# A change to a kernel

A Trainium2 kernel in Tile. Each change is traced through the code before it is run; then its result is given, and at the end why.

## The inputs

From the reference program:

~~~python
D_MODEL = 1024
BATCH = 1
SEQ = 1024
DEPTH = 1
EPS = 1e-6
A_HEAD_DIM = 64
A_HEADS_PER_GROUP = 4
A_GROUPS = ((128, 1), (512, 4), (2048, 16))
A_HEADS = A_HEADS_PER_GROUP * len(A_GROUPS)
A_WIDTH = A_HEADS * A_HEAD_DIM
A_OUT = A_HEADS_PER_GROUP * A_HEAD_DIM
A_ROT_DIM = A_HEAD_DIM // 4
A_ROPE_THETA = 500000.0
B_HEADS = 8
B_NOPE = 64
B_ROPE = 32
B_QK = B_NOPE + B_ROPE
B_V = 64
B_Q_RANK = 512
B_KV_RANK = 256
B_ROPE_THETA = 10000.0
B_BLOCK = 128
B_OUT = B_HEADS * B_V
D_FF = 4 * D_MODEL
IN_A = 3 * A_WIDTH
IN_B = B_Q_RANK + B_KV_RANK + B_ROPE
IN_G = 2 * D_MODEL
IN_TOTAL = IN_A + IN_B + IN_G
kernel_name = "hybrid_dilated_swa_mla_block"
_drawn_inputs = setup_inputs
def setup_inputs(seed: int = 0) -> dict:
    key = jax.random.key(seed)
    ks = jax.random.split(key, 18)
    f = jnp.float32
    def w(k, shape):
        return jax.random.normal(k, shape, f) * (shape[0] ** -0.5)
    def gain(k, n):
        return 1.0 + 0.05 * jax.random.normal(k, (n,), f)
    return {
        "x": jax.random.normal(ks[0], (BATCH, SEQ, D_MODEL), f),
        "norm_mix_pre": gain(ks[1], D_MODEL),
        "w_in": w(ks[2], (D_MODEL, IN_TOTAL)),
        "b_gate": 0.02 * jax.random.normal(ks[3], (IN_G,), f),
        "mla_q_norm": gain(ks[4], B_Q_RANK),
        "mla_w_uq": w(ks[5], (B_Q_RANK, B_HEADS * B_QK)),
        "mla_kv_norm": gain(ks[6], B_KV_RANK),
        "mla_w_ukv": w(ks[7], (B_KV_RANK, B_HEADS * (B_NOPE + B_V))),
        "w_o_a": w(ks[8], (A_OUT, D_MODEL)),
        "w_o_b": w(ks[9], (B_OUT, D_MODEL)),
        "w_out": w(ks[10], (D_MODEL, D_MODEL)),
        "norm_mix_post": gain(ks[11], D_MODEL),
        "norm_mlp_pre": gain(ks[12], D_MODEL),
        "w_ff1": w(ks[13], (D_MODEL, D_FF)),
        "w_ff2": w(ks[14], (D_FF, D_MODEL)),
        "norm_mlp_post": gain(ks[15], D_MODEL),
    }
def setup_inputs(seed=0):
    import zlib
    import numpy as np
    out = dict(_drawn_inputs(seed))
    spreads = {}
    factors = {'b_gate': 8.0}
    for name, (base, spread) in spreads.items():
        noise = np.random.default_rng([zlib.crc32(name.encode()), seed]).standard_normal(out[name].shape)
        drawn = base * np.exp(spread * noise) if base else spread * noise
        out[name] = __import__('jax').numpy.asarray(drawn.astype(out[name].dtype))
    for name, factor in factors.items():
        out[name] = (out[name] * factor).astype(out[name].dtype)
    return out
~~~

## The kernel

This version passes the check below. Parts that the changes do not touch are left out, as marked.

~~~python
from contextlib import ExitStack
from itertools import chain
import numpy as np
import concourse.bass as bass
import concourse.tile as tile
from concourse import mybir
from concourse.masks import make_identity
from concourse._compat import with_exitstack
F32 = mybir.dt.float32
F32R = mybir.dt.float32r
AF = mybir.ActivationFunctionType
ALU = mybir.AluOpType
AX = mybir.AxisListType
P = 128
S = 1024
D = 1024
KT = D // P
TT = S // P
# ... lines 19 to 24 left out
QR, KVR, ROPE = 512, 256, 32
BH, BQK, BV = 8, 96, 64
# ... lines 27 to 49 left out
def tile_hybrid_block(ctx: ExitStack, tc: tile.TileContext, a: dict):
    nc = tc.nc
    V, C, G, PE, SP = nc.vector, nc.scalar, nc.gpsimd, nc.tensor, nc.sync
    def pool(stack, name, side="left", **kw):
        return stack.enter_context(tc.tile_pool(name=name, bufs=1, side=side, reuse_waits="tile", **kw))
    def psum_pool(stack, name):
        return stack.enter_context(tc.tile_pool(name=name, bufs=1, space=bass.MemoryType.PSUM, reuse_waits="tile"))
    ctx.enter_context(tc.manual_schedule())
    const = pool(ctx, "const")
    dram = ctx.enter_context(tc.tile_pool(name="dram", bufs=1, space=bass.MemoryType.DRAM))
# ... lines 60 to 67 left out
    def bank(name, tag="n", bufs=None):
        return ps[0].tile([P, 512], F32, tag=tag, name=name, bufs=bufs or nbank[tag])
    def split(hi, lo, src, sub=None):
        C.copy(hi, src)
        (sub or V).tensor_sub(lo, src, f32(hi))
    def mm3(out, lhs, rhs, first, last):
        (lh, ll), (rh, rl) = lhs, rhs
        PE.matmul(out, lh, rh, start=first, stop=False)
        PE.matmul(out, lh, rl, start=False, stop=False)
        PE.matmul(out, ll, rh, start=False, stop=last)
    class Seven:
# ... lines 79 to 92 left out
        def times(self, out, u, name, b, first, last, cols=None):
            wh, wl = self.ops.pop((name, u)) if cols is None or cols[1] == 512 else self.ops[name, u]
            for k in range(4):
                c = slice(k * P, (k + 1) * P)
                bh, bl = self.b[b](k)
                if cols:
                    bh, bl = [x[:, slice(*cols)] for x in (bh, bl)]
                PE.matmul(out, wh[:, c], bh, start=first and k == 0, stop=False, skip_group_check=True)
                PE.matmul(out, wh[:, c], bl, start=False, stop=False, skip_group_check=True)
                PE.matmul(out, wl[:, c], bh, start=False, stop=k == 3, skip_group_check=True)
        def p1(self, u):
            z = bank("ps_z1", "n", self.n1)
            self.times(z, u, "a11", "b11", True, True)
            self.s1[u] = [z]
        def keep1(self, u):
            self.s1[u].append(self.work())
            C.copy(self.s1[u][1], self.s1[u][0])
        def p2(self, u):
            self.times(self.s1[u][0], u, "a12", "b21", False, True)
        def sums(self, u, new=None, eng=None):
            a11, _, a21, a22 = self.blocks(u)
# ... lines 114 to 121 left out
        def all_parts(self, u, x):
            if x:
                self.take(u, "a11", self.raw[u, 0][:, :512])
            s1, s2 = self.sums(u)
            yield
            self.sum_parts(u, s1, s2)
            yield
            if x:
                self.take(u, "a12", self.raw[u, 0][:, 512:])
            yield from self.late_parts(u, s2)
        def late_parts(self, u, s2, *eng):
# ... lines 133 to 136 left out
            yield
            self.take(u, "s3", s3, *eng)
            self.take(u, "s4", s4)
            yield
            self.take(u, "a22", a22)
            yield
        def unit(self, u, x, late=False):
# ... lines 144 to 147 left out
            zc, zb = bank("ps_zc", "b" if late else "c", self.nz), bank("ps_zb", "b", self.nz)
            if late:
                self.times(zc[:, :384], u, "s1", "t1", True, True, (0, 384))
# ... lines 151 to 153 left out
            yield
            if late:
                self.times(zc[:, 384:], u, "s1", "t1", False, True, (384, 512))
            else:
                self.times(zc, u, "s1", "t1", True, True)
# ... lines 159 to 163 left out
            yield
# ... lines 165 to 167 left out
            yield
            self.times(zc, u, "s4", "b22", False, True)
            V.tensor_add(u2, u2, zc)
            self.rest(u, 0, 1, u2)
            yield
# ... lines 173 to 175 left out
            yield
    HD = KT // 2
    gpre = const.tile([P, KT], F32, name="gpre")
    SP.dma_start(gpre, a["g_pre"])
    ident = const.tile([P, P], F32, name="ident")
    make_identity(nc, ident)
    mhalf = const.tile([P, TT], F32, name="mhalf")
    G.memset(mhalf, 0.5)
    C.activation(mhalf, mhalf, AF.Copy, scale=-1.0)
# ... lines 185 to 190 left out
    rq = const.tile([P, TT], F32, name="rq")
    r1 = const.tile([P, TT], F32, name="r1")
    r2 = const.tile([P, TT], F32, name="r2")
    kpe = const.tile([P, TT, ROPE], F32, name="kpe")
    def rsqrt(out, v):
        G.tensor_tensor(out, v, mhalf[:, :v.shape[1]], op=ALU.pow)
    vd = dram.tile([S, 6 * 192], F32, name="vd")
    rx = [dram.tile([192, S], F32, name=f"rx{i}") for i in range(2)]
    nx = dram.tile([1152, S], F32, name="nx")
    lat = [dram.tile([P, S], F32, name=f"lat{i}") for i in range(6)]
    st_oA, st_oB = ExitStack(), ExitStack()
    oA_pool = pool(st_oA, "oA", "right")
    oA = oA_pool.tile([P, 2, S], F32, name="oA")
    oA4 = [oA[:, i, c:c + 512] for i in range(2) for c in (0, 512)]
    st_x = ExitStack()
    X = {}
    def open_x(*names):
# ... lines 208 to 214 stand in the diff
    ptS = pool(st_p, "ptS")
    pwk = pool(st_p, "pwk")
    pop = pool(st_p, "pop")
    st_0 = ExitStack()
    p0 = pool(st_0, "p0", "right")
    xrow = [p0.tile([P, D], F32, name=f"xrow{t}") for t in range(TT)]
    rbc = p0.tile([P, 2, 512], F32, name="rbc")
    vos = oA.rearrange("p k t -> p (k t)")
    G.memset(vos[:, :1728], 1.0)
    def fetch_p(src):
        raw = praw.tile([P, 1024], F32, tag="raw", name="raw_p", bufs=4)[:, :src.shape[-1]]
        SP.dma_start(raw, src)
        return raw
    def op_p(src, sub=G):
        n = src.shape[-1]
        hi, lo = [pop.tile([P, 512], F32R, tag="op", name="op_p", bufs=17)[:, :n] for _ in range(2)]
        split(hi, lo, src, sub)
        return hi, lo
    def work_p():
        return oA4.pop() if last_unit else pwk.tile([P, 512], F32, tag="wk", name="wk", bufs=16)
    def tmp_p():
        return ptS.tile([P, 512], F32, tag="tS", name="tS_p", bufs=8)
    halves = [slice(0, 512), slice(512, S)]
# ... lines 238 to 243 left out
    def parts_v(i, m, eng=G):
        n = NV[i]
        raw = wv.pop((i, m))
        return [op_p(raw[:, c:c + n], e) for c, e in ((0, eng), (n, G))]
    row = lambda t: SP.dma_start(xrow[t], a["x"][t * P:(t + 1) * P, :])
    for k in range(KT):
        xraw.append([work_p() for _ in halves])
        for j, h in enumerate(halves):
            SP.dma_start(xraw[k][j], a["xT"][k * P:(k + 1) * P, h])
# ... lines 253 to 259 left out
    SP.dma_start(bgate, a["b_gate"])
    SP.dma_start(glat, a["g_lat"])
    ss = const.tile([P, TT], F32, name="ss")
    def square(t):
        if t % 2:
            C.activation(xrow[t], xrow[t], AF.Square, accum_out=ss[:, t:t + 1])
        else:
            V.tensor_tensor_reduce(out=xrow[t], in0=xrow[t], in1=xrow[t], scale=1.0, scalar=0.0,
                                   op0=ALU.mult, op1=ALU.add, accum_out=ss[:, t:t + 1])
    w1, w2 = [], []
    for k in range(KT):
        i, kk = divmod(k, HD)
        for j in range(2):
            hi, lo = X[QUARTER[i, j]]
            C.activation(hi[:, kk], xraw[k][j], AF.Copy, scale=gpre[:, k:k + 1])
# ... lines 275 to 284 left out
    def project(tiles, out, w, n):
        for k in range(KT):
            for t in tiles:
                hi, lo = X[QUARTER[k // HD, t // HD]]
                c = slice(t % HD * P, t % HD * P + P)
                mm3(out[t][:, :n], (hi[:, k % HD, c], lo[:, k % HD, c]), w[k], k == 0, k == KT - 1)
    def store_v(t, pp, i, scale):
        vo = vos[:, t % 3 * 576:t % 3 * 576 + 576]
        v4 = vo.rearrange("p (c u d) -> p c u d", c=3, u=3)
        C.activation(v4[:, :, 0:3:2, :], pp[:, :384].rearrange("p (c e d) -> p c e d", c=3, e=2), AF.Copy, scale=scale)
        SP.dma_start(vd[t * P:(t + 1) * P, i * 576:i * 576 + 576], vo)
    out1 = [bank("ps_v", tag, 2 if tag == "n" else 3) for tag in "nnbbbccc"]
# ... lines 297 to 303 left out
    for j in range(2):
        pr = bank("ps_r", "n", 2)
        for t in range(4):
            PE.transpose(pr[:, t * P:(t + 1) * P], r[:, 4 * j + t:4 * j + t + 1].to_broadcast([P, P]), ident)
        V.tensor_copy(rbc[:, j], pr)
    for t in range(2, TT):
        store_v(t, out1[t], 0, r[:, t:t + 1])
    out2 = {t: bank("ps_v", tag, 3) for t, tag in zip(range(4), "bbbc")}
    project(range(4), out2, w2, NV[1])
    for j in (1, 0):
# ... lines 314 to 316 left out
        for k in range(KT):
            hi, lo = X[QUARTER[k // HD, j]]
            split(hi[:, k % HD], lo[:, k % HD], xraw[k][j], G)
    st_0.close()
    open_x("t4", "t3", "t2")
    out2.update({t: bank("ps_v", tag, 2 if tag == "n" else 3) for t, tag in zip(range(4, TT), "nncc")})
    project(range(4, TT), out2, w2, NV[1])
    def store_2(t, scale):
        store_v(t, out2[t], 1, scale)
        C.activation(kpe[:, t, :], out2[t][:, 384:416], AF.Copy, scale=scale)
    NU = 17
    proj = Seven(lambda u, e: fetch_p(a["w_p"][2 * u + e]), {n: (lambda k, n=n: (X[n][0][:, k], X[n][1][:, k]))
                  for n in ("b11", "b21", "b22", "t1", "t2", "t3", "t4")},
# ... lines 330 to 333 left out
    for kk in range(HD):
        (b11, b12), (b21, b22) = [xraw[k] for k in (kk, kk + HD)]
        t1 = tmp_p()
# ... lines 337 to 361 left out
    done, leave = {}, []
    def put(u, e, j, z):
        tok = halves[j]
# ... lines 365 to 381 left out
        if u < 6:
            n = (2 * (u - 2) + e) * P
            SP.dma_start(nx[n:n + P, tok], z)
        elif u < 9:
            i = min(u - 6, 1)
            if u < 8 and e == j:
                C.activation(sums[i][j], z, AF.Square)
            else:
                s_ = work_p()
                C.activation(s_, z, AF.Square)
                G.tensor_add(sums[i][j], sums[i][j], s_)
            n = 2 * (u - 6) + e
            V.tensor_scalar(z, z, glat[:, n:n + 1], None, op0=ALU.mult)
            SP.dma_start(lat[n][:, tok], z)
        else:
            if last_unit:
                leave.append((zg[2 * (u - 9) + e][:, tok], z))
            else:
                SP.dma_start(zg[2 * (u - 9) + e][:, tok], z)
    def put_first(u, z):
        o = work_p()
        C.copy(o, z)
        put(u, 0, 0, o)
    proj.work, proj.first, proj.rest = work_p, put_first, put
    def mean_square(i, rank, out):
        pp = bank("ps_st", "c", 3)
        for t in range(TT):
            PE.matmul(pp[:, t:t + 1], sums[i][t // 4][:, t % 4 * P:t % 4 * P + P], ones, start=True, stop=True)
            yield
        V.tensor_scalar(out, pp[:, :TT], 1.0 / rank, EPS, op0=ALU.mult, op1=ALU.add)
# ... lines 412 to 415 left out
    for _ in proj.all_parts(0, False):
# ... lines 417 to 419 left out
    for u in range(NU):
# ... lines 421 to 425 left out
        for _ in proj.unit(u, u >= 2):
            next(more, None)
            for _ in range(2):
# ... lines 429 to 431 left out
        if u == 9:
            stats = chain(mean_square(0, KVR, rkv), mean_square(1, QR, rq))
# ... lines 434 to 440 left out
    pb = pool(stB, "pb", "right")
    stA = ExitStack()
    pqk = pool(stA, "pqk", "right")
    pa = pool(stA, "pa", "right")
    pmask = pool(stA, "pmask", "right")
    stR = ExitStack()
    pr_ = pool(stR, "pr", "right")
    st_w = ExitStack()
    pw = pool(st_w, "pw")
# ... lines 450 to 453 left out
    def fetch(src, rp=pw, bufs=4):
        raw = rp.tile([P, 1024], F32, tag="raw", name="raw", bufs=bufs)
        m = src.shape[-1]
        SP.dma_start(raw[:, :m], src)
        return raw[:, :m]
    def parts(raw, tag="W", size=768, bufs=8, sub=G):
        m = raw.shape[-1]
        hi = pw.tile([P, size], F32R, tag=tag, name=f"{tag}h", bufs=bufs)
        lo = pw.tile([P, size], F32R, tag=tag, name=f"{tag}l", bufs=bufs)
        split(hi[:, :m], lo[:, :m], raw, sub)
        return hi, lo
    def parts_g(raw, sub=G):
        return parts(raw, "wg", 1024, 4, sub)
# ... lines 467 to 475 left out
    def load_qk(j, g):
        for s_, (d, tag) in enumerate(((QT, "Q"), (KTt, "K"))):
            t_ = pqk.tile([HA + 1, S], F32, tag=tag, name=tag, bufs=5)
            d[j, g] = t_
            u = 6 * j + 3 * s_ + g
            for i in range(2):
                SP.dma_start(t_[8 * i:8 * i + 8], rx[i][8 * u:8 * u + 8])
            SP.dma_start(t_[16:HA], nx[48 * u:48 * u + 48])
        soon.append(lambda: G.memset(KTt[j, g][HA:HA + 1], -1.0))
    def load_v(g, pr):
        t_ = pa.tile([P, TT, 192], F32, tag="v", name="v", bufs=3)
        vt[g, pr] = t_
        c = (2 * g + pr) * 192
        src = vd[:, c:c + 192]
        if g == 0:
            SP.dma_start(t_, src.rearrange("(b p) c -> p b c", p=P))
        elif g == 1:
            src = src.rearrange("(h p d) c -> p d h c", h=2, d=4)
            for d in range(4):
                SP.dma_start(t_[:, 2 * d:2 * d + 2], src[:, d])
        else:
            SP.dma_start(t_, src.rearrange("(p b) c -> p b c", b=TT))
# ... lines 498 to 517 stand in the diff
        (V.tensor_copy if j or g else C.copy)(qh, QT[j, g][0:HA])
        C.copy(kh, KTt[j, g][0:HA])
        return qh, kh
    w_uq = [fetch(a["w_uq"][:, k * 768:k * 768 + 768]) for k in range(4)]
    fetch_q(0)
    madd, padd, p01 = [pmask.tile([P, n], F32, name=f"mask{i}") for i, n in enumerate((256, P, P))]
    ropes = p1.tile([P, S], F32, name="ropes")
    cb, sb = [ropes[:, c:c + 256].rearrange("p (t c) -> p t c", t=TT) for c in (0, 256)]
    r_ = [ropes[:, c:c + 128].rearrange("p (t c) -> p t c", c=32) for c in (512, 640, 768, 896)]
    spare = [r_[:2], r_[2:]]
    SP.dma_start(madd, a["band_add"])
    load_qk(0, 1)
    fetch_q(1)
    SP.dma_start(cb, a["cos_b"])
    SP.dma_start(sb, a["sin_b"])
    load_qk(0, 2)
    for t_, n in ((padd, "par_add"), (p01, "par_01")):
        SP.dma_start(t_, a[n])
    mgs = [pa.tile([P, 256], F32, name=f"mg{i}") for i in range(2)]
    for x in mgs:
        G.memset(x, 0.0)
    wuq = [parts(x) for x in w_uq[:2]]
    first = rounded(0, 0)
    wuq += [parts(x) for x in w_uq[2:]]
    qps = [parts_q(0)]
    while soon:
        soon.pop(0)()
    chores += [lambda: load_v(0, 0), lambda: load_qk(1, 0), lambda: load_v(1, 0), lambda: load_v(2, 0), lambda: load_qk(1, 1)]
    chores += [lambda x=x: SP.dma_start(*x) for x in leave]
# ... lines 547 to 556 left out
    def maxima(j, g, b0, qh, kh):
        n = 2 if g < 2 else 4
        pm = bank("ps_m").rearrange("p (b c) -> p b c", b=n)
        todo = []
        for b in range(b0, b0 + n):
# ... lines 562 to 567 left out
            PE.matmul(dst, tokens(qh, g, b), rhs, start=True, stop=True)
            todo.append((b, dst, mask, hi - lo))
        for b, dst, mask, m in todo:
            junk = pa.tile([P, 256], F32, tag="junk", name="junk", bufs=1)
            V.tensor_tensor_reduce(out=junk[:, :m], in0=dst, in1=mask, scale=1.0, scalar=-BIG,
                                   op0=ALU.add, op1=ALU.max, accum_out=mgs[(3 * j + g) % 2][:, 32 * b:32 * b + 1])
    def shift_a(j, g):
        row = QT[j, 0][HA:HA + 1]
        for hf in range(2):
            pm = bank("ps_mT")
            PE.transpose(pm[:, :P], mgs[(3 * j + g) % 2][:, hf * P:hf * P + P], ident)
            for b in range(4):
                src = pm[32 * b:32 * b + 1, :P]
                if g == 0:
                    C.copy(row[:, (hf * 4 + b) * P:(hf * 4 + b + 1) * P], src)
# ... lines 583 to 588 left out
    def rows(j, g):
        SP.dma_start(QT[j, g][HA:HA + 1], QT[j, 0][HA:HA + 1])
    def shifts(j):
        for g in range(3):
            for n, b in enumerate(range(0, TT, 2 if g < 2 else 4)):
                if n == 0:
                    now = near.pop()
# ... lines 596 to 600 left out
                yield 500 if j else 800
        yield 800
# ... lines 603 to 605 left out
        yield 2000
    def attend_a(j):
        pr, e = divmod(j, 2)
# ... lines 609 to 612 left out
        def pv(g, b, rhs, out, bk):
            PE.matmul(out, vt[g, pr][:, b, e * 64:e * 64 + P], rhs, start=bk not in seen, stop=False, skip_group_check=True)
            seen.add(bk)
        def keep_band(pt, f0, f1):
            for q in range(4):
                c0, c1 = max(f0, q * P), min(f1, (q + 1) * P)
                o, s_ = c0 - q * P, -1 if q % 2 else 1
                G.affine_select(out=pt[:, c0:c1], in_=pt[:, c0:c1], compare_op=ALU.is_ge, fill=0.0, base=s_ * o,
                                pattern=[[s_, c1 - c0]], channel_multiplier=-s_)
        def scores(g, b0):
            pq = bank("ps_sA")
            pt = pa.tile([P, 512], F32, tag="pA", name="pA", bufs=4)
            q, k = QT[j, g], KTt[j, g]
            if g < 2:
                n = TT if g == 0 else 2
                for b in (b0, b0 + 1):
                    lo, hi = band(b if g == 0 else b % 2, n)
                    o = (b % 2) * 256
                    PE.matmul(pq[:, o + lo:o + hi], tokens(k, g, b), other(q, g, b), start=True, stop=True)
                f0 = band(b0 if g == 0 else 0, n)[0]
                f1 = 256 + band(b0 + 1 if g == 0 else 1, n)[1]
                C.activation(pt[:, f0:f1], pq[:, f0:f1], AF.Exp, scale=A_SCALE)
                keep_band(pt, f0, f1)
                return pt
            for b in range(b0, b0 + 4):
                o = (b % 4) * P
                PE.matmul(pq[:, o:o + P], tokens(k, g, b), tokens(q, g, b), start=True, stop=True)
            C.activation(pt, pq, AF.Exp, scale=A_SCALE)
            pt4 = pt.rearrange("p (b c) -> p b c", b=4)
            V.scalar_tensor_tensor(pt4, pt4, BIG, p01.unsqueeze(1).to_broadcast([P, 4, P]), op0=ALU.min, op1=ALU.mult)
# ... lines 643 to 663 left out
        for g, b0 in [(g, b) for g in range(2) for b in range(0, TT, 2)] + [(2, 0), (2, 4)]:
            late.append((g, b0, scores(g, b0)))
            yield 350
            if len(late) > 2:
                values(*late.pop(0))
        for l in late:
            yield 420
            values(*l)
        mine, its = (slice(0, 64), slice(64, 128)) if e == 0 else (slice(64, 128), slice(0, 64))
        back = lambda x: x.rearrange("p (i k) -> p k i", k=2)
        po2 = po.rearrange("p (k i) -> p k i", k=2)
        C.copy(back(oA[mine, pr]), po2[mine])
        if e == 0:
            Lp[0] = pw.tile([P, 1024], F32, tag="raw", name="Lp", bufs=4)
        V.tensor_copy(back(Lp[0][mine]), po2[its])
        if e == 1:
            L = Lp[0]
            def norm(c):
                n = slice(c, c + P)
                V.reciprocal(L[:, n], L[:, n])
                G.tensor_mul(oA[:, pr, n], oA[:, pr, n], L[:, n])
            chores.extend(lambda c=c: norm(c) for c in range(0, S, P))
    Lp = [None]
    kvh = pkv.tile([P, 2, S], F32R, name="kvh")
    kvl = pkv.tile([P, 2, S], F32R, name="kvl")
    def rope_b(v, c, s, n):
        t1, t2 = spare[0]
        spare.reverse()
        G.tensor_mul(t1, v, c)
        G.tensor_mul(t2[:, :, 0:16], v[:, :, 16:32], s[:, :, 0:16])
        G.tensor_mul(t2[:, :, 16:32], v[:, :, 0:16], s[:, :, 16:32])
        G.tensor_add(v, t1, t2)
# ... lines 696 to 732 stand in the diff
        for hf in range(2):
            take = keys_b(0, hf)
# ... lines 735 to 746 stand in the diff
        yield 1300
        for b in range(NB):
            values_b(0, b, "n")
            yield 420
    ups = Filler(query_steps())
    def latents_kv():
        raws = [fetch(lat[i]) for i in range(2)]
        def times_r(j):
            pr = bank("ps_r")
            for t in range(4):
                PE.transpose(pr[:, t * P:(t + 1) * P], rkv[:, 4 * j + t:4 * j + t + 1].to_broadcast([P, P]), ident)
            for i in range(2):
                V.tensor_mul(raws[i][:, halves[j]], raws[i][:, halves[j]], pr)
        chores.extend(lambda j=j: times_r(j) for j in range(2))
        chores.extend(lambda i=i: split(kvh[:, i], kvl[:, i], raws[i], G) for i in range(2))
    NR = BQK + 1
    stK = ExitStack()
    KTh, KTl, QTh, QTl, mxp = [], [], [], [], []
    toks = halves
    wu = []
    def open_b():
        pk_ = pool(stK, "pk")
        mxp.append(pk_)
        for n, d, q in (("KTh", KTh, 2), ("KTl", KTl, 2), ("QTh", QTh, 1), ("QTl", QTl, 1)):
            d += [pk_.tile([NR, S], F32R, name=f"{n}{i}") for i in range(q)]
        for t_, x in [(KTh[0], -1.0), (KTh[1], -1.0), (KTl[0], 0.0), (KTl[1], 0.0), (QTl[0], 0.0)]:
            chores.append(lambda t_=t_, x=x: G.memset(f32(t_[96:97]), x))
    def third_b():
        pk_ = pool(stK, "pk3")
        for n, d in (("QTh", QTh), ("QTl", QTl)):
            d.append(pk_.tile([NR, S], F32R, name=f"{n}1"))
        G.memset(f32(QTl[1][96:97]), 0.0)
        for n, d, x in (("KTh", KTh, -1.0), ("KTl", KTl, 0.0)):
            d.append(pk_.tile([NR, S], F32R, name=f"{n}2"))
            G.memset(f32(d[2][96:97]), x)
    vB, vpool = {}, []
    def keys_b(pr, hf, tag="d"):
        tok = slice(hf * 512, hf * 512 + 512)
        pp = bank("ps_kB", tag)
        for k in range(2):
            o = slice(k * 512 + pr * P, k * 512 + pr * P + P)
            mm3(pp, (wu[0][0][:, o], wu[0][1][:, o]), (kvh[:, k, tok], kvl[:, k, tok]), k == 0, k == 1)
        def take(e):
# ... lines 790 to 802 stand in the diff
            mx[h] = mxp[0].tile([P, 2, TT], F32, tag="mx", name="mx", bufs=2)
        for hf in range(2):
            pq = bank("ps_mB", "d")
            PE.matmul(pq, QTh[h % 2][0:BQK, t * P:(t + 1) * P],
                      KTh[h % 3][0:BQK, hf * 512:hf * 512 + 512], start=True, stop=True)
            V.reduce_max(mx[h][:, hf, t:t + 1], pq, axis=AX.X)
        if t % 4 == 3:
            c = slice(t - 3, t + 1)
            V.tensor_max(mx[h][:, 0, c], mx[h][:, 0, c], mx[h][:, 1, c])
    def shift_b(h, hf):
        pq = bank("ps_mBT", "d")
        PE.transpose(pq[0:4, 0:P], mx[h][:, 0, hf * 4:hf * 4 + 4], ident)
        mT = ropes[0:4, hf * P:hf * P + P]
        C.copy(mT, pq[0:4, 0:P])
        row = ropes[96:97, toks[hf]]
        SP.dma_start(row.rearrange("o (b p) -> o b p", b=4), mT)
        return lambda: C.copy(QTh[h % 2][96:97, toks[hf]], row)
    def kpe_b(hf):
        pq = bank("ps_kpe", "d")
        for t in range(4):
            PE.transpose(pq[0:ROPE, t * P:t * P + P], kpe[:, 4 * hf + t, :], ident)
        split(KTh[0][64:96, toks[hf]], KTl[0][64:96, toks[hf]], pq[0:ROPE])
        for x in (KTh, KTl):
            V.tensor_copy(x[1][64:96, toks[hf]], f32(x[0][64:96, toks[hf]]))
    def first_b():
        yield 0
        yield 0
        for t in range(TT):
            max_b(0, t)
            yield 0
        yield 0
        put = [shift_b(0, hf) for hf in range(2)]
        yield 0
        for x in put:
            x()
        yield 0
    def values_b(bt, b, tag="d"):
        pp = bank("ps_vB", tag)
        for k in range(2):
            o = slice(k * 512 + bt * 256, k * 512 + bt * 256 + 256)
            tok = slice(b * P, (b + 1) * P)
            mm3(pp[:, :256], (kvh[:, k, tok], kvl[:, k, tok]), (wu[1][0][:, o], wu[1][1][:, o]), k == 0, k == 1)
        for u in range(2):
            i, bufs = (0, 2 * NB) if (b < NB if bt == 0 else u == 1 and 0 < b <= NB) else (1, 24 - 2 * NB)
            vtile = vpool[i].tile([P, 2, 192], F32R, tag="vB", name=f"vB_{bt}_{b}_{u}", bufs=bufs)
# ... lines 848 to 851 left out
            src = pp[:, u * 128:u * 128 + 128].rearrange("p (e d) -> p e d", e=2)
            split(dst[:, 0], dst[:, 1], src)
    open_b()
    near = [first]
    for ns in shifts(0):
        ups.run(ns)
        if soon:
            soon.pop(0)()
        elif chores:
            chores.pop(0)()
    for j in range(NJ):
# ... lines 863 to 869 left out
        for i, ns in enumerate(attend_a(j)):
# ... lines 871 to 881 left out
            if soon:
                soon.pop(0)()
            elif chores and (j < 2 or i % 2 and 2 * j - 4 < i < 10):
                chores.pop(0)()
# ... lines 886 to 898 left out
    oB = oB_pool.tile([P, 4, S], F32, name="oB")
# ... lines 900 to 902 left out
    def scores_b(h, b, hf, on_act, sub=G):
        ks, qs = slice(b * P, (b + 1) * P), slice(hf * 512, hf * 512 + 512)
        pq = bank("ps_sB", "s", 2)
        mm3(pq, (KTh[h % 3][:, ks], KTl[h % 3][:, ks]), (QTh[h % 2][:, qs], QTl[h % 2][:, qs]), True, True)
# ... lines 907 to 909 left out
        C.activation(pf, pq, AF.Exp, scale=B_SCALE)
        if on_act:
            C.copy(ph, pf)
# ... lines 913 to 916 left out
    def end_b(h, hf, po):
        c = slice(hf * 512, hf * 512 + 512)
        mine, its = (slice(0, 64), slice(64, 128)) if h % 2 == 0 else (slice(64, 128), slice(0, 64))
        if h % 2 == 0 and hf == 0:
            LpB[h // 2] = pw.tile([P, 1024], F32, tag="raw", name="LpB", bufs=4)
        C.copy(oB[mine, h // 2, c], po[mine])
        V.tensor_copy(LpB[h // 2][mine, c], po[its])
    def norm_b(pr, c, n=P, rows=slice(0, P)):
        c = slice(c * n, c * n + n)
        V.reciprocal(LpB[pr][rows, c], LpB[pr][rows, c])
        if rows.stop == P:
            V.tensor_mul(oB[:, pr, c], oB[:, pr, c], LpB[pr][:, c])
    LpB, pos, take = {}, {}, {}
    late, rows_b = [], []
    def values_times(h, b, hf, ph, pl):
        if b == 0:
            pos[h, hf] = bank("ps_oB", "o", 2)
        o = slice((h % 2) * 64, (h % 2) * 64 + P)
        vtile = vB[h // 2, b]
        mm3(pos[h, hf], (vtile[:, 0, o], vtile[:, 1, o]), (ph, pl), b == 0, b == TT - 1)
# ... lines 937 to 940 left out
    def parts_out(i, src, hi, lo):
        oh[i], ol[i] = hi, lo
        split(hi, lo, src)
    def halves_out(i, src):
        for hf in range(2):
            hi, lo = [pw.tile([P, 768], F32R, tag="W", name="ohw", bufs=8)[:, :512] for _ in range(2)]
            parts_out((i, hf), src[:, hf * 512:hf * 512 + 512], hi, lo)
    def wg_out(i, steps):
        wg = [pw.tile([P, 1024], F32R, tag="wg", name="ohg", bufs=4) for _ in range(2)]
        steps.append(lambda: parts_out(2 + i, oB[:, i], *wg))
    LAST = (11, 13, 14, 15)
    for h in range(BH):
        odd = h % 2
        side = [[] for _ in range(2 * TT)]
        first = 5 if odd else 3
        if h + 1 < BH:
            for hf in range(2):
                if odd:
                    side[2 * hf].append(lambda hf=hf: take.__setitem__(hf, keys_b((h + 1) // 2, hf)))
# ... lines 960 to 965 stand in the diff
            for t in range(TT):
                side[first + t].append(lambda t=t: max_b(h + 1, t))
        else:
            wg_out(1, side[6])
            side[8].append(lambda: halves_out(4, oB[:, 2]))
            side[0].append(lambda: w_o.append(fetch(a["w_o"][0])))
            side[3].append(lambda: w_o.append(parts(w_o.pop())))
            side[4].append(lambda: w_o.append(fetch(a["w_o"][1])))
            side[13].append(lambda: w_o.append(parts(w_o.pop())))
            for c in range(TT):
                side[3 + c + c // 3].append(lambda c=c: norm_b(3, c, rows=slice(0, 64)))
        if h == 5:
            wg_out(0, side[5])
        if h == 6:
            for i in range(2):
                side[2 * i].append(lambda i=i: parts_out(i, oA[:, i], kvh[:, i], kvl[:, i]))
        if h == 0:
            for i, d in enumerate((KTh, KTl)):
                side[7 + 4 * i].append(lambda d=d: C.copy(d[2][64:96], f32(d[0][64:96])))
            for b in range(NB, TT):
                side[b - NB].append(lambda b=b: values_b(0, b))
            for c in range(TT):
                side[TT + c].append(lambda: chores.pop(0)())
        if h == 2:
            for b in range(TT):
                side[2 * b + 1].append(lambda b=b: values_b(1, b))
        if h > 1:
            if not odd:
                for c in range(5):
                    side[11 + c].append(lambda c=c: norm_b(h // 2 - 1, c))
            else:
                for c in range(5, TT):
                    side[(c - 4 if h == 7 else c + 8)].append(lambda c=c: norm_b((h - 2) // 2, c))
        for i in range(2 * TT):
            b, hf = divmod(i, 2)
            on_act = first <= i < first + TT if h + 1 < BH else i % 2
            late.append((h, b, hf) + scores_b(h, b, hf, on_act, V if h == BH - 1 and i in LAST else G))
            for f in side[i]:
                f()
            if len(late) > 3:
                values_times(*late.pop(0))
    for l in late:
        values_times(*l)
    for c in range(4):
        n = slice(c * 256, c * 256 + 256)
# ... lines 1011 to 1020 left out
    last_h = pg.tile([P, S], F32R, name="last_h")
    last_l = pg.tile([P, S], F32R, name="last_l")
    oh[5], ol[5] = last_h, last_l
    def signal(f, hf):
        tok = slice(hf * 512, hf * 512 + 512)
        sg = []
        for i in range(2):
            s_ = pg.tile([P, 512], F32, tag="sg", name="sg", bufs=12)
            SP.dma_start(s_, zg[2 * f + i][:, tok])
            sg.append(s_)
        return sg
    def sigmoids(f):
        for hf in range(2):
            for i, s_ in enumerate(sgs[f, hf]):
                C.activation(s_, s_, AF.Sigmoid, bias=bgate[:, i * KT + f:i * KT + f + 1])
    def parts_w(raw):
        hi, lo = [pg.tile([P, 768], F32R, tag="wo", name="wog", bufs=4) for _ in range(2)]
        split(hi, lo, raw, G)
# ... lines 1039 to 1041 left out
    for c in range(4):
        n = slice(c * 256, c * 256 + 256)
        split(last_h[:, n], last_l[:, n], oB[:, 3, n], G)
# ... lines 1045 to 1049 left out
    acth = act_pool.tile([P, KT, S], F32R, name="acth")
    actl = act_pool.tile([P, KT, S], F32R, name="actl")
    st_wo = ExitStack()
    pwo = pool(st_wo, "pwo", "right")
    def parts_o(raw, p, bufs, sub=G):
        hi = p.tile([P, 1024], F32R, tag="wo", name="woh", bufs=bufs)
        lo = p.tile([P, 1024], F32R, tag="wo", name="wol", bufs=bufs)
        split(hi, lo, raw, sub)
        return [(hi[:, :512], lo[:, :512]), (hi[:, 512:], lo[:, 512:])]
    def product(pp, f, hf, ks, w, first, last):
        tok = slice(hf * 512, hf * 512 + 512)
        for k in ks:
            c = slice(k * P, (k + 1) * P)
            o = (oh[k, hf], ol[k, hf]) if k == 4 else (oh[k][:, tok], ol[k][:, tok])
            mm3(pp, (w[0][:, c], w[1][:, c]), o, k == first, k == last)
    def mix(f, hf, pa_, pb_):
        tok = slice(hf * 512, hf * 512 + 512)
        sg = sgs.pop((f, hf))
        for i, pp in enumerate((pa_, pb_)):
            V.tensor_mul(sg[i], pp, sg[i])
        V.tensor_add(sg[0], sg[0], sg[1])
        C.copy(acth[:, f, tok], sg[0])
        G.tensor_sub(actl[:, f, tok], sg[0], f32(acth[:, f, tok]))
    wo = []
    pend = []
    def finish(f, w, pp):
        for hf in range(2):
            product(pp[hf][1], f, hf, range(5, 6), w, 2, 5)
            mix(f, hf, *pp[hf])
    raw_o = {f: fetch(a["w_o"][f]) for f in (2,)}
    for f in range(KT):
# ... lines 1081 to 1087 left out
        pp = [[bank("ps_o", "n", 8) for _ in range(2)] for _ in range(2)]
        for hf in range(2):
            product(pp[hf][0], f, hf, range(2), w_o[f], 0, 1)
        for hf in range(2):
# ... lines 1092 to 1115 left out
    def fetch_f(src, p=None, tag="raw", bufs=4):
        raw = (p or pq_).tile([P, 1024], F32, tag=tag, name="raw_f", bufs=bufs)
        SP.dma_start(raw, src)
        return raw
    def op_parts(src, sub=G):
# ... lines 1121 to 1136 left out
    def out_mm(nh, t, w):
        tok = slice(t * P, (t + 1) * P)
        pp = bank("ps_mix", "n", 4)
# ... lines 1140 to 1150 left out
        o = po_.tile([P, 512], F32, tag="o2", name="o2", bufs=1)
# ... lines 1152 to 1155 left out
        C.activation(junk(), xts[t], AF.Square, accum_out=sq[:, 2, s1])
# ... lines 1157 to 1164 left out
    def keep(t, src, i0=0):
        todo = [(slice(i * HD, i * HD + HD), slice(t * P, (t + 1) * P), src[i]) for i in range(i0, 2)]
        for k, tok, x in todo:
# ... lines 1168 to 1172 left out
    for t in range(TT):
        pp = out_mm(0, t, wo)
# ... lines 1175 to 1178 left out
        C.activation(pp, pp, AF.Square, accum_out=sq[:, 0, t:t + 1])
# ... lines 1180 to 1191 left out
    def half(i, j):
        tok = slice(j * 512, j * 512 + 512)
# ... lines 1194 to 1196 left out
        V.scalar_tensor_tensor(o, z, 0.0, z, op0=ALU.max, op1=ALU.mult)
# ... lines 1198 to 1220 left out
    def spread(t, src, t3, r11, r21, low):
        b = t - HD
        tk, tok = slice(b * P, (b + 1) * P), slice(t * P, (t + 1) * P)
        p22 = src[1]
        t1, t2 = [sq4(tmp()) for _ in range(2)]
# ... lines 1226 to 1318 left out
        (b11, b12), (b21, b22) = [(r_[:, :512], r_[:, 512:]) for r_ in (rw[c, 2 * p], rw[c, 2 * p + 1])]
# ... lines 1320 to 1325 left out
        (s1, s2), (t1, t2) = ts[c, p], tt[c, p]
# ... lines 1327 to 1351 left out
        src = [parts_2(c, n, p) for p in range(len(CHUNKS[c]))]
# ... lines 1353 to 1374 left out
        for i, _ in enumerate(ff1.unit(f, x, f == 0)):
# ... lines 1376 to 1394 left out
    def product_2(c, n, b, py, first=True):
        for p in range(len(CHUNKS[c])):
            (lh, ll), (rh, rl) = ops2[c, n, p]
            col = slice(b * P, (b + 1) * P)
            out = py[:, (b % 2) * 512:(b % 2) * 512 + 512]
            for l, r_, e in ((lh, rh, 0), (lh, rl, 1), (ll, rh, 2)):
                PE.matmul(out, l[:, col], r_, start=first and p == 0 and e == 0, stop=p == len(CHUNKS[c]) - 1 and e == 2,
# ... lines 1402 to 1404 left out
    def end_sum(t, y, h=None):
        j = p2_.tile([P, D], F32, tag="junk", name="j2")
        c = slice(0, D) if h is None else slice(h * 512, h * 512 + 512)
        C.activation(j[:, c], y[:, c], AF.Square, accum_out=sf[:, h or 0, t:t + 1])
    def end_scale(t):
        s1 = slice(t, t + 1)
# ... lines 1411 to 1414 left out
    def end_gain(t, *engs):
        yg[t] = p2_.tile([P, D], F32, tag="rw", name="yg", bufs=4)
        for eng, c in zip(engs, halves if len(engs) > 1 else [whole]):
            eng.tensor_mul(yg[t][:, c], ys[t][:, c], gain[:, c])
    def end_store(t, c):
        y = ys[t][:, c]
        V.scalar_tensor_tensor(y, yg[t][:, c], sf[:, 2, t:t + 1], hres[t][:, c], op0=ALU.mult, op1=ALU.add)
        SP.dma_start(a["out"][t * P:(t + 1) * P, c], y)
# ... lines 1423 to 1425 left out
    def parts_u(c, j):
        n = slice(j * 512, j * 512 + 512)
        uo[j] = [op_parts(ru[c, i][:, n], V) for i in range(2)]
    def parts_w2(c):
        for i in range(2):
            for nh in range(2):
                x = rw[c, i][:, nh * 512:nh * 512 + 512]
                hi, lo = [p2_.tile([P, 512], F32R, tag="opw", name="oph", bufs=NOW) for _ in range(2)]
                split(hi, lo, x, G)
                wo2[i, nh] = hi, lo
    for i, (c, n) in enumerate(steps2):
# ... lines 1437 to 1440 left out
        for j in range(2):
# ... lines 1442 to 1450 left out
            else:
                C.copy(acc, py2)
# ... lines 1453 to 1455 left out
        if last:
# ... lines 1457 to 1472 left out
            if n in (7, 4):
                for t in range(4) if n == 7 else range(4, TT):
                    hres[t] = fetch_f(hd[t], *((pq_, "x" if t < 2 else "raw") if t < 4 else (p2_, "ru")))
    whole, halves = slice(0, D), [slice(0, 512), slice(512, D)]
    ys = [R23[:, b] for b in range(HD)] + [R47[:, b] for b in range(HD)]
    for t in range(TT):
        col = slice(t % HD * P, t % HD * P + P)
        py = wide("ps_y", bufs=4)
        for nh in range(2):
            ns = slice(nh * 512, nh * 512 + 512)
            for i in range(2):
                uh, ul = uo[t // HD][i]
                mm3(py[:, ns], (uh[:, col], ul[:, col]), wo2[i, nh], i == 0, i == 1)
# ... lines 1486 to 1489 left out
        else:
            end_store(t - 2, whole)
            for nh in range(2):
                V.tensor_add(ys[t][:, halves[nh]], ys[t][:, halves[nh]], py[:, halves[nh]])
                end_sum(t, ys[t], nh)
            end_gain(t, G, V)
        if 1 < t < TT - 1:
            end_store(t - 2, whole)
        end_scale(t)
    for t in (TT - 2, TT - 1):
        for n in halves:
            end_store(t, n)
    for st in (st_2, st_w2, st_s, st_q, st_ps):
        st.close()
def _tables():
    pos = np.arange(S, dtype=np.float32)
    def cs(theta, rot):
        half = rot // 2
        inv = np.float32(theta) ** (-(np.arange(half, dtype=np.float32) * np.float32(2.0) / np.float32(rot)))
        ang = (pos[:, None] * inv.astype(np.float32)[None, :]).astype(np.float64)
        c, s = np.cos(ang).astype(np.float32), np.sin(ang).astype(np.float32)
# ... lines 1511 to 1517 stand in the diff
    band = (c - p >= 0) & (c - p <= 128)
# ... lines 1519 to 1525 stand in the diff
    }
def _kmajor(w, n):
    k, m = w.shape
    return np.ascontiguousarray(w.reshape(k // P, P, m // n, n).transpose(2, 1, 0, 3).reshape(m // n, P, (k // P) * n))
def _layout(i):
    x = i["x"][0]
    w_in = i["w_in"]
    col = lambda v: np.ascontiguousarray(v.reshape(-1, P).T)
    o = 2304
    cols = np.arange(w_in.shape[1])
    base = [s * 768 + (g * 4 + j) * HA for j in range(NJ) for s in range(2) for g in range(3)]
    x1, x2, rest = [np.concatenate([cols[b + c:b + e] for b in base]) for c, e in ((0, 8), (8, 16), (16, HA))]
    units = []
    for c in range(2):
        for n, xs in enumerate((x1, x2)):
            m = 1024 + (2 * c + n) * 32
            units += [xs[96 * c:96 * c + 96], rest[m:m + 32]]
    units.append(rest[:1024])
# ... lines 1544 to 1549 stand in the diff
    out = {
        "x": x, "xT": x.T, "g_pre": col(i["norm_mix_pre"]), "b_gate": col(i["b_gate"]),
        "w_v1": _kmajor(w_in[:, 1536:1920], 384)[0],
# ... lines 1553 to 1559 stand in the diff
        "g_post": i["norm_mix_post"], "g_mlp": i["norm_mlp_pre"], "g_last": i["norm_mlp_post"],
        "w_ff1": _kmajor(i["w_ff1"], P), "w_ff2": i["w_ff2"],
    }
    out.update(_tables())
    return {k: np.ascontiguousarray(v) for k, v in out.items()}
def kernel(**inputs):
    import concourse.bacc as _bacc
    from concourse.bass_utils import run_bass_kernel_spmd as _run
    nc = _bacc.Bacc("TRN2", target_bir_lowering=False, num_devices=1, dynamic_dma_scratch_size=1024)
    arrays, aps = {}, {}
    for name, v in _layout({k: np.asarray(v) for k, v in inputs.items()}).items():
        arrays[f"in_{name}"] = v
        aps[name] = nc.dram_tensor(f"in_{name}", v.shape, mybir.dt.from_np(v.dtype), kind="ExternalInput").ap()
    aps["out"] = nc.dram_tensor("out_0", (S, D), F32, kind="ExternalOutput").ap()
    with tile.TileContext(nc) as tc:
        tile_hybrid_block(tc, aps)
    res = _run(nc, [arrays], core_ids=[0])
    return res.results[0]["out_0"].reshape(1, S, D)
~~~

## The check

Each version is built for the chip and then run in the instruction-level simulator with its race detector on. The run must end, and the outputs must be finite and agree with the reference within bounds. A version can fail by a data race, a semaphore race, a deadlock, NaN or inf, wrong values, a read of memory that it has not written, or a refusal by the build. The simulator fills memory that was never written with NaN and refuses most reads of bytes that still belong to an earlier tile. Tile gives a tile its slot at its first write; tiles of one tag take their slots in the order in which the code first writes them, while other ready work may be reordered; a deadlock over slots is found when the kernel is built.

## Change 1, to the kernel above

~~~diff
--- before.py
+++ after.py
@@ -208,7 +208,7 @@
         for n in names:
             px_ = pool(st_x, f"x_{n}", "right")
             X[n] = [px_.tile([P, HD, 512], F32R, name=f"x_{n}{c}") for c in "hl"]
-    open_x("b22", "b21", "t1", "b11")
+    open_x("b11", "t1", "b21", "b22")
     QUARTER = {(0, 0): "b11", (0, 1): "t1", (1, 0): "b21", (1, 1): "b22"}
     st_p = ExitStack()
     praw = pool(st_p, "praw")
@@ -498,20 +498,27 @@
     chores, soon = [], []
     load_qk(0, 0)
     q_raw = {}
-    Qtok = pb.tile([P, TT, BH * BQK], F32, name="Qtok")
+    qd = [dram.tile([P, S], F32, name=f"qd{i}") for i in range(6)]
+    def stage():
+        return pb.tile([P, S], F32, tag="q", name="stage", bufs=2)
     def fetch_q(i):
-        if i < 2:
-            q_raw[i] = [pa.tile([P, 512], F32, tag="pA", name="q_raw", bufs=4) for _ in range(2)]
-        else:
-            o = (3072, 4608)[i - 2]
-            q_raw[i] = [Qtok.rearrange("p t c -> p (t c)")[:, o + c:o + c + 512] for c in (0, 512)]
+        raw = stage().rearrange("p (k t) -> p k t", k=4)
+        c = slice(i * 256, (i + 1) * 256)
         for k in range(4):
-            SP.dma_start(q_raw[i][k // 2][:, k % 2 * 256:k % 2 * 256 + 256], lat[2 + k][:, i * 256:(i + 1) * 256])
+            SP.dma_start(raw[:, k], lat[2 + k][:, c])
+        table = pa.tile([P, 2, 256], F32, tag="rt", name="rot_b", bufs=2)
+        SP.dma_start(table, a["rot_b"][:, :, c])
+        q_raw[i] = raw, table
     def parts_q(i):
-        qp = [pw.tile([P, 1024], F32R, tag="wg", name="qp", bufs=4) for _ in range(2)]
-        for c, src in zip(halves, q_raw.pop(i)):
-            split(qp[0][:, c], qp[1][:, c], src, G if i else V)
-        return [x.rearrange("p (k t) -> p k t", k=4) for x in qp]
+        pr = bank("ps_r")
+        for t in range(2):
+            PE.transpose(pr[:, t * P:(t + 1) * P], rq[:, 2 * i + t:2 * i + t + 1].to_broadcast([P, P]), ident)
+        raw, table = q_raw.pop(i)
+        qp = [pw.tile([P, 1024], F32R, tag="wg", name="qp", bufs=4).rearrange("p (k t) -> p k t", k=4) for _ in range(2)]
+        for c in (slice(0, 2), slice(2, 4)):
+            V.tensor_mul(raw[:, c], raw[:, c], pr[:, :256].unsqueeze(1).to_broadcast([P, 2, 256]))
+            split(qp[0][:, c], qp[1][:, c], raw[:, c], G if i else V)
+        return qp[0], qp[1], table
     def rounded(j, g):
         qh = pr_.tile([HA, S], F32R, tag="qh", name="qh", bufs=2)
         kh = pr_.tile([HA, S], F32R, tag="kh", name="kh", bufs=2)
@@ -696,37 +703,48 @@
     NB = 5
     ready = []
     def query_steps():
-        bc = lambda x, t: x[:, t, :].unsqueeze(1).to_broadcast([P, 4, 32])
-        def four(t, c):
-            qh, ql = qps[t // 2]
-            o = t % 2 * P
-            pp = bank("ps_uq", "d", 2)
-            for k in range(4):
-                w = [x[:, c * 384:c * 384 + 384] for x in wuq[k]]
-                mm3(pp[:, :384], (qh[:, k, o:o + P], ql[:, k, o:o + P]), w, k == 0, k == 3)
-                if k < 3:
-                    yield 480
-            q = Qtok[:, t, c * 384:(c + 1) * 384]
-            C.activation(q, pp[:, :384], AF.Copy, scale=rq[:, t:t + 1])
-            rope_b(q.rearrange("p (h d) -> p h d", d=BQK)[:, :, 64:96], bc(cb, t), bc(sb, t), 4)
-            yield 480
+        done = []
+        def two(i, n):
+            qh, ql, table = qps[i]
+            pp = bank("ps_uq", "d", 2).rearrange("p (f t) -> p f t", f=2)
+            for e in range(2):
+                c = slice((2 * n + e) * P, (2 * n + e + 1) * P)
+                for k in range(4):
+                    mm3(pp[:, e], [x[:, c] for x in wuq[k]], (qh[:, k], ql[:, k]), k == 0, k == 3)
+                    if k == 1:
+                        while done:
+                            done.pop(0)()
+                    if e == 0 or k < 3:
+                        yield 320
+            o = pa.tile([P, 2, 256], F32, tag="qs", name="qs", bufs=4)
+            if n:
+                C.copy(o, pp)
+            else:
+                o2 = pa.tile([P, 2, 256], F32, tag="qs", name="qs", bufs=4)
+                for x, y in ((o, 0), (o2, 1)):
+                    V.tensor_mul(x, pp, table[:, y].unsqueeze(1).to_broadcast([P, 2, 256]))
+                G.tensor_sub(o[:, 0], o[:, 0], o2[:, 1])
+                G.tensor_add(o[:, 1], o[:, 1], o2[:, 0])
+            for e in range(2):
+                done.append(lambda e=e: SP.dma_start(qd[2 * n + e][:, i * 256:(i + 1) * 256], o[:, e]))
+            yield 320
         def rope_k(n):
             rope_b(kpe[:, 4 * n:4 * n + 4], cb[:, 4 * n:4 * n + 4], sb[:, 4 * n:4 * n + 4], 4)
-        for t in range(TT):
-            i = t // 2
-            if t % 2 == 0 and i < 3:
+        for i in range(4):
+            if i < 3:
                 qps.append(parts_q(i + 1))
-            if t % 2 == 0 and i < 2:
+            if i < 2:
                 fetch_q(i + 2)
-            if t in (4, 5):
-                rope_k(t - 4)
-            if t == 5:
+                rope_k(i)
+            if i == 2:
                 wu.append(fetch(a["w_uk"]))
-            if t == 6:
+            if i == 3:
                 wu.append(fetch(a["w_uv"]))
-                wu[0] = parts_g(wu[0])
-            for c in range(2 if t < 6 else 1):
-                yield from four(t, c)
+            for n in range(3 if i < 2 else 2):
+                yield from two(i, n)
+        yield from two(2, 2)
+        wu[0] = parts_g(wu[0])
+        load_q(0)
         for hf in range(2):
             kpe_b(hf)
             yield 430
@@ -735,12 +753,12 @@
             take(0)
             yield 1280
             take(1)
-        yield from four(6, 1)
-        queries_b(0, 0)
-        yield 430
-        yield from four(7, 1)
-        queries_b(0, 1)
-        yield 430
+        for hf in range(2):
+            queries_b(0, hf)
+        yield from two(3, 2)
+        while done:
+            done.pop(0)()
+        load_q(1)
         ready.append(True)
         yield 840
         wu[1] = parts_g(wu[1])
@@ -790,13 +808,17 @@
             i = (2 * pr + e) % 3
             split(KTh[i][0:64, tok], KTl[i][0:64, tok], pp[e * 64:e * 64 + 64])
         return take
+    qst = {}
+    def load_q(h):
+        qst[h] = stage()
+        p0_ = h % 2 * 64
+        SP.dma_start(qst[h][0:64], qd[2 + h // 2][p0_:p0_ + 64])
+        for i in range(2):
+            SP.dma_start(qst[h][64 + 16 * i:80 + 16 * i], qd[i][16 * h:16 * h + 16])
     def queries_b(h, hf):
         e = h % 2
         tok = slice(hf * 512, hf * 512 + 512)
-        pq = bank("ps_qB", "d")
-        for t in range(4):
-            PE.transpose(pq[0:BQK, t * P:(t + 1) * P], Qtok[:, hf * 4 + t, h * BQK:(h + 1) * BQK], ident)
-        split(QTh[e][0:BQK, tok], QTl[e][0:BQK, tok], pq[0:BQK])
+        split(QTh[e][0:BQK, tok], QTl[e][0:BQK, tok], qst[h][0:BQK, tok])
     mx = {}
     def max_b(h, t):
         if t == 0:
@@ -960,6 +982,8 @@
                     for e in range(2):
                         side[2 * hf + e].append(lambda hf=hf, e=e: take[hf](e))
                 side[3 * odd + hf].append(lambda hf=hf: queries_b(h + 1, hf))
+                if h + 2 < BH and hf:
+                    side[8].append(lambda: load_q(h + 2))
                 i = first + 5 + 3 * hf
                 side[i].append(lambda hf=hf: rows_b.append(shift_b(h + 1, hf)))
                 side[min(i + 3, 15)].append(lambda: rows_b.pop(0)())
@@ -1511,7 +1535,8 @@
         lay = lambda x: np.ascontiguousarray(x.reshape(TT, P, rot).transpose(1, 0, 2))
         return c, s, lay(np.concatenate([c, c], 1)), lay(np.concatenate([-s, s], 1))
     ca, sa = cs(500000.0, 16)[:2]
-    _, _, cb, sb = cs(10000.0, ROPE)
+    c_, s_, cb, sb = cs(10000.0, ROPE)
+    rot_b = np.stack([np.tile(x.T, (BH, 1)) for x in (c_, s_)], 1)
     rot = np.stack([np.tile(x.T, (P // 8, 1)) for x in (ca, sa)])
     rot[0, 96:], rot[1, 96:] = 1, 0
     p, c = np.arange(P)[:, None], np.arange(256)[None, :]
@@ -1519,7 +1544,7 @@
     par = (np.arange(P)[:, None] - np.arange(P)[None, :]) % 2 == 0
     f = np.float32
     return {
-        "rot_a": rot, "cos_b": cb, "sin_b": sb,
+        "rot_a": rot, "rot_b": rot_b, "cos_b": cb, "sin_b": sb,
         "band_add": np.where(band, f(0), f(NEG)).astype(f),
         "par_add": np.where(par, f(0), f(NEG)).astype(f),
         "par_01": par.astype(f),
@@ -1544,6 +1569,8 @@
     units += [cols[o + QR:o + QR + KVR], cols[o:o + QR]]
     for f in range(KT):
         units += [cols[3104 + c * D + f * P:][:P] for c in range(2)]
+    q_cols = np.arange(BH * BQK).reshape(BH, BQK)
+    q_cols = np.concatenate([q_cols[:, c].ravel() for c in (slice(64, 80), slice(80, 96), slice(0, 64))])
     ukv = i["mla_w_ukv"].reshape(KVR, BH, 128)
     w_o = np.concatenate([_kmajor(i["w_o_a"], P), _kmajor(i["w_o_b"], P)], 2)
     wout = i["w_out"].reshape(KT // 2, 2, P, 2, 512).transpose(3, 0, 2, 1, 4).reshape(2, KT // 2, P, 1024)
@@ -1553,7 +1580,7 @@
         "w_v2": _kmajor(np.concatenate([w_in[:, 1920:2304], w_in[:, o + QR + KVR:3104]], 1), 416)[0],
         "w_p": _kmajor(w_in[:, np.concatenate(units)], P),
         "g_lat": col(np.concatenate([i["mla_kv_norm"], i["mla_q_norm"]])),
-        "w_uq": _kmajor(i["mla_w_uq"], 768)[0],
+        "w_uq": _kmajor(i["mla_w_uq"][:, q_cols], 768)[0],
         "w_uk": _kmajor(ukv[:, :, :64].reshape(KVR, 512), 512)[0],
         "w_uv": _kmajor(ukv[:, :, 64:].reshape(KVR, 512), 512)[0],
         "w_o": w_o, "w_out": wout,
~~~

### Trace

1. The hunks, in order.
- `open_x`: pool order of b11, t1, b21, b22 reversed on the right side.
- `Qtok` (24 KiB per partition) removed; six DRAM tiles `qd`; tag "q" in `pb` (2 × 4 KiB); tag "rt" in `pa` (2 × 2 KiB); `parts_q` gains PE transposes into a "ps_r" bank of tag "n" and a multiply by `rq`.
- `query_steps`: `two(i, n)` makes Q feature-major in a "d" bank, tag "qs" (4 × 2 KiB), deferred stores to `qd` through `done`.
- Tail of `query_steps`: `queries_b(0, hf)`, `two(3, 2)`, flush, `load_q(1)`.
- `load_q` added; `queries_b` reads `qst[h]`.
- Head loop: `load_q(h + 2)` in `side[8]`.
- Host: `rot_b` table, `q_cols` permutation of `w_uq`.

2. Pool order. All four pools still enter `st_x`, and `X` is addressed by name. Only addresses move. Lines that close single X pools, if any, are left out.

3. Space. 24 KiB leaves `pb`; 8 KiB ("q") + 4 KiB ("rt") + 8 KiB ("qs") = 20 KiB arrives. The right side shrinks by 4 KiB, so no overflow follows.

4. Layout. `q_cols` orders columns as dims 64:80 of all 8 heads (128 columns, block 0), dims 80:96 (block 1), then dims 0:64 (512 columns, blocks 2 to 5, two heads each). In `two`, block `2n+e` is `c`, and `lhsT = wuq[k][:, c]`, `rhs = qh[:, k]` gives [128 features, 256 tokens]. For n = 0, `o = pp·cos`, `o2 = pp·sin`; then `o[:,0] = x1·cos − x2·sin` and `o[:,1] = x2·cos + x1·sin`. The old `rope_b` with `[-s, s]` gave the same. `rot_b` is `tile(x.T, (8, 1))` = [128, S], stacked to [128, 2, S]; row `16h + j` holds frequency j. `load_q` takes rows `h % 2 * 64` of `qd[2 + h // 2]` and rows `16h` of `qd[0]`, `qd[1]` into partitions 64:80 and 80:96. The mapping matches the old `h * BQK` order.

5. Scaling by `rq`. Transposing `rq[:, 2i+t]` broadcast to [P, P] puts token p's scale in column p on every partition, so `pr[:, :256]` scales tokens `256i` to `256i+255`. `V.tensor_mul` has one PSUM input, which is legal. The scale is per token and commutes with the projection. `rq` comes from `mean_square(1, QR, rq)` in the projection phase; the line that drains `stats` is left out.

6. Two groups in one bank. `pp[:, 0]` and `pp[:, 1]` share a bank. The Trainium skill, page "PSUM — Partial Sum Buffer", states that a first matmul clears the written-bits of the bank but not the data. Group e = 0 ends at k = 3 before e = 1 issues `start=True`, and no matmul returns to columns 0:256. Its data survives for the read.

7. Slots. Tag "q": `fetch_q(0)`, `fetch_q(1)` fill both; `parts_q(0)` frees one; at i = 0 `parts_q(1)` precedes `fetch_q(2)`, at i = 1 `parts_q(2)` precedes `fetch_q(3)`, at i = 2 `parts_q(3)` frees the last. `load_q(0)` finds a free slot. Tag "rt": table 2 is fetched at i = 0 before `two(0, 0)` reads table 0, so SP stalls on that slot. The readers of table 0 (two `V.tensor_mul`, behind matmuls on `wuq`, `qps[0]`) could need later SP work only through unseen interleaved attention steps; whether such a cycle forms is not decidable from the printed lines. Tag "wg", 4 slots: `parts_q(2)` at i = 1 needs `qps[0]`'s slots, read out by `two(0, 2)` already. `parts_q(3)` follows `two(1, 2)`. `parts_g(wu[0])` follows `two(2, 2)`, which releases `qps[2]`. That count holds.

8. Which stores are issued when? `done` is flushed only at `if k == 1: while done` inside the next `two`, and by the explicit loop after `two(3, 2)`. The call order is (0,0), (0,1), (0,2), (1,0), (1,1), (1,2), (2,0), (2,1), (3,0), (3,1), (2,2), then `load_q(0)`. During (2,2), at e = 0, k = 1, the stores of (3,1) are issued: `qd[2][:, 768:1024]` and `qd[3][:, 768:1024]`. The stores of (3,0), to `qd[0]` and `qd[1]`, were issued during (3,1). After (2,2), `done` holds `qd[4][:, 512:768]` and `qd[5][:, 512:768]`.

9. Does `load_q(0)` read unwritten bytes? It reads `qd[2][0:64]`, `qd[0][0:16]`, `qd[1][0:16]`, all 1024 columns. By step 8 every column block i = 0 to 3 of these three tiles was stored earlier in program order. The pending stores concern `qd[4]`, `qd[5]` only. The DRAM tiles come from a pool, so the read depends on the traced writes. `load_q(1)` follows the final flush. `qd[4]`, `qd[5]` are first read by `load_q(4)`, long after. The lambda binds `e=e`, and `i`, `n`, `o` belong to each generator call, so the deferred stores are right.

10. Tag "qs". (i,0) takes 2 slots, (i,1) and (i,2) one each. `o` of one call is stored during the matmuls of the next, before that call's tile is written. At most `o`, `o2` and one predecessor are live, within 4. After (2,2) its `o` stays live until (3,2), k = 1; nothing else takes "qs" between.

11. Head loop and tag "q". `queries_b(0, hf)` releases `qst[0]` before the loop. At h = 0: `side[0]`, `side[1]` read `qst[1]`; `side[8]` loads `qst[2]`. At h = 1: `side[3]`, `side[4]` read `qst[2]`, `side[8]` loads `qst[3]`. At h = 5: loads `qst[7]`; h = 6 reads it and `h + 2 < BH` is false. The condition `and hf` appends the load once. The lambda's `h` is used within the same trip. Each head is written before it is read.

12. Operands. `split` reads `qst[h][0:96]` from partition 0 into F32R; `V.tensor_sub` has both SBUF inputs starting at partition 0. `G.tensor_sub` and `G.tensor_add` touch SBUF tiles only. The first reads `o[:,0]`, `o2[:,1]`, the second `o[:,1]`, `o2[:,0]`; they are disjoint. DMAs into partitions 64:80 and 80:96 are plain fp32 copies from SP.

13. Moved `rope_k`. It now runs at i = 0 and 1; `cb`, `sb` are loaded before `shifts(0)` and `kpe` in the projection phase. `wu[0] = parts_g(wu[0])` precedes `keys_b(0, hf)`; `kvh` comes from `latents_kv` chores, whose timing is in left-out lines. The yields before `keys_b` were 14 × 4 × 480 = 26880; now 11 × 8 × 320 = 28160, so `keys_b` starts no earlier than before. Tag "raw": `w_uk` is now held from i = 2 until after (2,2), with `w_uv`, alongside `Lp` and the two latent raws; the exact overlap against 4 slots depends on left-out lines.

14. Weighing. No printed line shows a certain fault. The possible ones are a slot cycle on "rt" or "raw" (steps 7, 13), then the pool reorder (step 2), all resting on unseen lines. The riskiest new access is `load_q(0)` reading `qd` behind deferred stores; it is closed by `if k == 1: while done: done.pop(0)()` inside `two(2, 2)`, which issues the last `qd[2]` store first. The forecast is a pass.

Verdict before the run: it passes the check (chance of passing: 62 in 100).

### Result

The version passed the check.

## Why change 1 passed

A near version read memory that it had not written, or went out of bounds:

~~~text
RuntimeError: Attempt to read data for sbuf tensor QTh1_5413 (id: 810) accessed memory that's potentially conflicting with
  - x_t3h_750 (line 210, id: 95)
  - x_t2l_756 (line 210, id: 98)
~~~

From that version to this one:

~~~diff
--- before.py
+++ after.py
@@ -983,6 +983,6 @@
                         side[2 * hf + e].append(lambda hf=hf, e=e: take[hf](e))
                 side[3 * odd + hf].append(lambda hf=hf: queries_b(h + 1, hf))
-            if h + 2 < BH:
-                side[8].append(lambda: load_q(h + 2))
+                if h + 2 < BH and hf:
+                    side[8].append(lambda: load_q(h + 2))
                 i = first + 5 + 3 * hf
                 side[i].append(lambda hf=hf: rows_b.append(shift_b(h + 1, hf)))
~~~

The most fragile spot was the head loop, where the new `load_q(h + 2)` line sits directly above the `shift_b` lines. `QTh` tiles have `NR = BQK + 1` = 97 rows, and `scores_b` reads all of them through `QTh[h % 2][:, qs]`. `queries_b` writes only `0:BQK`. Row 96 of `QTl` is memset; row 96 of `QTh` is written only by `C.copy(QTh[h % 2][96:97, toks[hf]], row)`, one half per call.

`if h + 2 < BH and hf:` stays inside `for hf in range(2)`, so the `shift_b` lines, as in the original kernel, are scheduled for both halves. In the near version the `if` stands outside that loop and captures those lines, which then run once per trip with the leftover `hf` = 1, and not at all at `h` = 6. Columns 0:512 of row 96 of `QTh1` are never written. `first_b` covers both halves for head 0 only, in `QTh[0]`.

The message names `QTh1_5413` against the earlier tiles `x_t3h_750` and `x_t2l_756`; it names no instruction, and the reader is likely `scores_b` at head 1, `hf` = 0. The rule is the check's, shown by the message: most reads of bytes still belonging to an earlier tile are refused, this one among them. The writer of those bytes follows from the code. Neither version was run on a chip.

The trace in hindsight. The forecast was right. Steps 8, 9 and 11 carried it: each `qd` block and each `qst[h]` is written before it is read. Step 11 noted "`and hf` appends the load once" but never checked that the `shift_b` lines stay inside the `hf` loop, nor who writes row 96 of `QTh`; step 14 ranked `load_q(0)` riskiest instead.

Step 9 is false in "`qd[4]`, `qd[5]` are first read by `load_q(4)`": with `2 + h // 2`, `qd[5]` is first read by `load_q(6)`.

Steps 2, 5, 7 and 13 rested on left-out lines. The pass settles, for the build and simulator, that no slot cycle forms on "rt" or "raw" and that the pool reorder is harmless.

To carry over. When a conditional is inserted into a loop that schedules per-half steps, check by indentation which neighbouring lines fall under it. Then list the writer of every row and column range that the later matmul reads, including an extra row filled by a separate copy.
